# A change to a kernel

A Trainium2 kernel in raw Bass. Each change is traced through the code before it is run; then its result is given, and at the end why.

## The inputs

From the reference program:

~~~python
D_MODEL = 1024
BATCH = 1
SEQ = 512
DEPTH = 2
GRID_W = 64
CTX_LEN = 256
D_MIX = D_MODEL
D_RWKV = D_MIX // 4
RWKV_HEAD_DIM = 64
RWKV_HEADS = D_RWKV // RWKV_HEAD_DIM
DECAY_LORA = 64
ICL_LORA = 64
D_CONV = D_MIX // 4
CONV_WIDTH = 3
D_ATTN = D_MIX // 2
DIFF_HEAD_DIM = 64
DIFF_V_DIM = 2 * DIFF_HEAD_DIM
DIFF_HEADS = D_ATTN // DIFF_V_DIM
Q_BLOCK = 128
ROPE_THETA = 10000.0
ROPE_AXIS_DIM = DIFF_HEAD_DIM // 2
NORM_EPS = 1e-6
RWKV_GN_EPS = 64e-5
IN_SPLITS = (D_RWKV, D_RWKV, D_RWKV, DECAY_LORA, DECAY_LORA, ICL_LORA, ICL_LORA, D_RWKV,
             D_CONV, D_CONV, D_CONV, D_CONV,
             D_ATTN, D_ATTN, D_ATTN, D_ATTN)
D_IN = 4 * D_RWKV + 2 * DECAY_LORA + 2 * ICL_LORA + 4 * D_CONV + 4 * D_ATTN
CHUNK = 64
N_LEFT_CHUNKS = 8
BAND = (N_LEFT_CHUNKS + 1) * CHUNK
HEAD_DIM = 64
N_HEADS_A = 8
N_HEADS_B = 8
A_W = N_HEADS_A * HEAD_DIM
B_W = N_HEADS_B * HEAD_DIM
MIX_W = A_W + B_W
REL_CLIP = 256
LRU_WIDTH = D_MODEL
LRU_BLOCKS = 4
CONV_WIDTH_2 = 4
def setup_inputs(seed=0):
    out = dict(first_inputs(seed))
    for name, value in second_inputs(seed + 1).items():
        if name != "x":
            out[name + "_2"] = value
    return out
def setup_inputs(seed=0):
    import zlib
    import numpy as np
    out = dict(_drawn_inputs(seed))
    spreads = {}
    factors = {'rwkv_w_up': 5.761,
     'rwkv_ln_g': 3.906,
     'rwkv_ln_b': 30.235,
     'diff_subln_g': 2.734,
     'rg_b_a_2': 58.555,
     'rg_b_i_2': 27.394}
    for name, (base, spread) in spreads.items():
        noise = np.random.default_rng([zlib.crc32(name.encode()), seed]).standard_normal(out[name].shape)
        drawn = base * np.exp(spread * noise) if base else spread * noise
        out[name] = __import__('jax').numpy.asarray(drawn.astype(out[name].dtype))
    for name, factor in factors.items():
        out[name] = (out[name] * factor).astype(out[name].dtype)
    return out
~~~

## The kernel

This version passes the check below. Parts that the changes do not touch are left out, as marked.

~~~python
import math
from contextlib import ExitStack
import numpy as np
import concourse.bass as bass
from concourse import mybir
ALU = mybir.AluOpType
ACT = mybir.ActivationFunctionType
AXX = mybir.AxisListType.X
F32 = mybir.dt.float32
F32R = mybir.dt.float32r
P = 128
D = 1024
NB = D // P
SEQ, CTX = 512, 256
TOK = SEQ + CTX
# ... lines 16 to 31 left out
    at, out = start, {}
# ... lines 33 to 36 left out
LROW, LROWS = row_table(LAYER_VECS)
B2ROW, B2ROWS = row_table(BLOCK2_VECS)
def constant_columns():
    cols, parts = {}, []
    def put(name, a):
        cols[name] = (sum(p.shape[1] for p in parts), a.shape[1])
        parts.append(a.astype(np.float32))
# ... lines 44 to 50 left out
    for d in range(2):
        before = t[:, None] < s[None, :] if d == 0 else t[:, None] > s[None, :]
# ... lines 53 to 60 left out
    put("reset", np.tile((np.arange(TOK) % CH != 0), (P, 1)))
# ... lines 62 to 72 left out
def build_program(nc, t, out):
    with ExitStack() as ctx:
        base = (nc.sbuf_base + 63) // 64 * 64
        here = [base]
        def place(name, shape, dt=F32, at=None):
            size = int(np.prod(shape[1:])) * 4
            off = here[0] if at is None else at
            if at is None:
                here[0] += (size + 63) // 64 * 64
            return nc.alloc_sbuf_tensor_at(name, [int(x) for x in shape], dt, offset=off)
        xT = place("xT", [P, NB, TOK])
        at_h = here[0]
        hhi = place("hhi", [P, NB, TOK], F32R)
        hlo = place("hlo", [P, NB, TOK], F32R)
        wraw = place("wraw", [P, 2, 8, P])
        at_whi1 = here[0] + 8 * P * 4
        whi = place("whi", [P, 2, 8, P], F32R)
        at_wlo1 = here[0] + 8 * P * 4
# ... lines 91 to 101 stand in the diff
        at_a = here[0]
        arena_size = nc.sbuf_usable_end - at_a
        def arena(name, shape, dt=F32, off=0):
            size = int(np.prod(shape[1:])) * 4
            assert off + size <= arena_size, (name, off + size, arena_size)
            return place(name, shape, dt, at=at_a + off)
        def arena2(name, shape, dt=F32, off=0):
            size = int(np.prod(shape[1:])) * 4
            assert off + size <= 2 * NB * TOK * 4, (name, off + size)
            return place(name, shape, dt, at=at_h + off)
        K1 = 1024
        def kview(w):
            return w.rearrange("(k p) n -> p k n", p=P)
# ... lines 115 to 118 left out
        PW = [ctx.enter_context(nc.psum_tensor(f"PW{i}", [P, 1024], F32)) for i in range(4)]
        def bank(i):
            return PW[i // 2][:, (i % 2) * 512:(i % 2) * 512 + 512]
        sems = {}
        def S(name):
            if name not in sems:
                sems[name] = ctx.enter_context(nc.semaphore(name))
            return sems[name]
        totals = {}
        class Signal:
            def __init__(self, name, total):
                self.sem, self.base = S(name), totals.get(name, 0)
# ... lines 131 to 135 left out
        def add_stage(name, body, iters, ntok, rhs, outs):
            st = dict(name=name, body=body, iters=iters, ntok=ntok, rhs=rhs, outs=outs, U=len(body), no=len(outs))
            if stages:
                l = stages[-1]
                st["g0"], st["o0"] = l["g0"] + l["U"] * l["iters"], l["o0"] + l["no"] * l["iters"]
                l["next"] = body[0]
            else:
                st["g0"], st["o0"] = 0, 0
            st["next"] = None
            assert st["U"] % 2 == 0 and st["no"] % 2 == 0
            stages.append(st)
            return st
        def plain(name, w, col, nblk, ntok, rhs, evac):
            v = kview(w)
            body = [(v, 0, 8, col + P * j, 2 * P, j, True, True) for j in range(2)]
            return add_stage(name, body, nblk // 2, ntok, rhs, [("act", evac)] * 2)
# ... lines 152 to 165 left out
        def wait_pos(eng, sem, value):
            if not isinstance(value, int) or value > 0:
                eng.wait_ge(sem, value)
        def sp_stage(sp, st):
            def do(i, last):
                for u, (v, k0, kb, c0, cstep, o, first, fin) in enumerate(st["body"]):
                    g = i * st["U"] + (st["g0"] + u)
                    wait_pos(sp, S("w_split"), g - 1)
                    sp.dma_start(wraw[:, u % 2, 0:kb, :], v[:, k0:k0 + kb, bass.ds(i * cstep + c0, P)]) \
                        .then_inc(S(f"w_landed{u % 2}"), 16)
            run_turns(sp, st, do)
        def hi_part(act, i, st, u, desc):
            g = i * st["U"] + (st["g0"] + u)
            slot = u % 2
            act.wait_ge(S(f"w_landed{slot}"), (i * (st["U"] // 2) + (st["g0"] // 2 + u // 2)) * 16 + 16)
            wait_pos(act, S("w_used"), g - 1)
            kb = desc[2]
            act.activation(whi[:, slot, 0:kb, :], wraw[:, slot, 0:kb, :], ACT.Copy).then_inc(S("w_hi"), 1)
        def lo_part(dve, i, st, u, desc):
            g = i * st["U"] + (st["g0"] + u)
            slot = u % 2
            dve.wait_ge(S("w_hi"), g + 1)
            kb = desc[2]
            dve.tensor_tensor(wlo[:, slot, 0:kb, :], wraw[:, slot, 0:kb, :], whi[:, slot, 0:kb, :].bitcast(F32),
                              ALU.subtract).then_inc(S("w_split"), 1)
        def split_and_evac(eng, which, part, st):
            def do(i, last):
                for u, desc in enumerate(st["body"]):
# ... lines 194 to 201 left out
                    if desc[7] and st["outs"][o][0] == which:
                        eng.wait_ge(S("w_used"), i * st["U"] + (st["g0"] + u + 1))
                        st["outs"][o][1](eng, i, o, PW[o % 2][:, 0:st["ntok"]]) \
                            .then_inc(S(f"evac_done{o % 2}"), 1)
# ... lines 206 to 208 left out
        def pe_stage(pe, st):
            def do(i, last):
                for u, (v, k0, kb, c0, cstep, o, first, fin) in enumerate(st["body"]):
                    g = i * st["U"] + (st["g0"] + u)
                    pe.wait_ge(S("w_split"), g + 1)
                    if first:
                        wait_pos(pe, S(f"evac_done{o % 2}"), i * (st["no"] // 2) + (st["o0"] // 2 + o // 2))
                    rhi, rlo = st["rhs"]
                    for s0, s1 in SEGS[st["ntok"]]:
                        acc = PW[o % 2][:, s0:s1]
                        for k in range(kb):
                            if "ready" in st and isinstance(i, int) and i == 0 and u == 0 and s0 == 0:
                                pe.wait_ge(*st["ready"](k))
                            a, b = first and k == 0, fin and k == kb - 1
                            pe.matmul(acc, whi[:, u % 2, k, :], rhi[:, k0 + k, s0:s1], start=a, stop=False)
                            pe.matmul(acc, wlo[:, u % 2, k, :], rhi[:, k0 + k, s0:s1], start=False, stop=False)
                            last_mm = pe.matmul(acc, whi[:, u % 2, k, :], rlo[:, k0 + k, s0:s1], start=False, stop=b)
                    last_mm.then_inc(S("w_used"), 1)
            run_turns(pe, st, do)
        phases = []
        def phase(name, **engines):
            phases.append(engines)
        def to(dest, func=ACT.Copy, ntok=None):
            def ev(eng, i, o, acc):
                n = acc.shape[1]
                d = dest[:, bass.ds(i * 2 + o, 1), 0:n].rearrange("p a n -> p (a n)")
# ... lines 235 to 240 stand in the diff
        lamp = arena("lamp", [P, 2, 2, 64], off=28 * K1)
        n_in = [0]
        def sp_inputs(sp):
            def load(dst, src):
                sp.dma_start(dst, src).then_inc(S("inputs"), 16)
                n_in[0] += 16
            for dst, src in ((const[:, :], t["const"]), (crow[0:8, :], t["c"][0].rearrange("(k p) -> k p", p=P)),
                             (crow[8:16, :], t["c_ctx"].rearrange("(k p) -> k p", p=P))):
                sp.dma_start(dst, src).then_inc(S("first_inputs"), 16)
# ... lines 250 to 279 left out
            for g in range(MSLOTS, MGROUPS):
                sp.wait_ge(S("mod_used"), g - MSLOTS + 1)
# ... lines 282 to 286 left out
        def load_mod(eng, g):
            src = kview(t["mod_w"][g // 6])[:, :, (g % 6) * 512:(g % 6) * 512 + 512]
            eng.dma_start(mslots[g % MSLOTS][:, :, :], src).then_inc(S(f"mod_landed{g % MSLOTS}"), 16)
        N_INPUTS = 2 + 12 * DEPTH + 9 + DEPTH
        def pe_inputs(pe):
# ... lines 292 to 308 left out
            for T in range(NT):
                if T >= 2:
                    pe.wait_ge(S("xT_ready"), T - 1)
                for b in range(NB):
                    ins = pe.transpose(PW[T % 2][:, b * P:(b + 1) * P], xtok[:, T, b * P:(b + 1) * P], ident)
                ins.then_inc(S("xT_turned"), 1)
            for g in range(MFIRST, MGROUPS):
                mod_group(g)
            pe.wait_ge(S("mod_rows"), MGROUPS)
            for b in range(4 * MGROUPS):
                ins = pe.transpose(bank(7)[:, 2 * b:2 * b + 2], mrow[0:2, b * P:(b + 1) * P], ident[0:2, 0:2])
            ins.then_inc(S("mod_turned"), 1)
# ... lines 321 to 326 stand in the diff
            for i, n in ((0, LROWS), (1, LROWS), (2, B2ROWS)):
                ins = dve.tensor_copy(VC[:, i, 0:n], bank(6)[:, i * P:i * P + n])
            ins.then_inc(S("VC_ready"), 1)
            for T in range(NT):
                dve.wait_ge(S("xT_turned"), T + 1)
                dve.tensor_copy(xT[:, :, T * P:(T + 1) * P], PW[T % 2][:, :].rearrange("p (b n) -> p b n", b=NB)) \
                   .then_inc(S("xT_ready"), 1)
# ... lines 334 to 336 left out
            dve.tensor_reduce(sm[:, 0:4], lamp[:].rearrange("p l a b -> p (l a) b"), AXX, ALU.add) \
               .then_inc(S("lam_sums"), 1)
            dve.wait_ge(S("lam_exps"), 1)
            for l in range(DEPTH):
                init = 0.8 - 0.6 * math.exp(-0.3 * l)
                dve.tensor_tensor(sm[:, 8 + l:9 + l], sm[:, 4 + 2 * l + 1:4 + 2 * l + 2],
                                  sm[:, 4 + 2 * l:4 + 2 * l + 1], ALU.subtract)
# ... lines 344 to 348 left out
            E, A, Q, R, Z = (ltmp[:, i, :] for i in range(5))
# ... lines 350 to 374 left out
        def act_inputs(act):
# ... lines 376 to 380 left out
            act.activation(cs[:, :, 1], bank(6)[:, 504:512], ACT.Silu).then_inc(S("silu_c"), 1)
# ... lines 382 to 389 left out
            act.activation(sm[:, 4:8], sm[:, 0:4], ACT.Exp).then_inc(S("lam_exps"), 1)
            act.activation(ltmp[:, 1, :], VC[:, 2, B2ROW["lam"]:B2ROW["lam"] + 8], ACT.Abs)
            act.drain()
            act.activation(ltmp[:, 0, :], ltmp[:, 1, :], ACT.Exp, scale=-1.0).then_inc(S("lam_exps"), 1)
# ... lines 394 to 397 left out
        def stream_phase(*sts, before=(), pe=None, dve=None, act=None):
            if before and "ready" in before[-1]:
                sts[0]["ready"] = before[-1]["ready"]
            def engine(which, stage, after):
                def run(e):
                    for part in before:
                        if which in part:
                            part[which](e)
                    for st in sts:
                        stage(e, st)
                    if after:
                        after(e)
                return run
            phase(sts[0]["name"], sp=lambda sp: [sp_stage(sp, st) for st in sts], pe=engine("pe", pe_stage, pe),
                  act=engine("act", lambda e, st: split_and_evac(e, "act", hi_part, st), act),
                  dve=engine("dve", lambda e, st: split_and_evac(e, "dve", lo_part, st), dve))
# ... lines 414 to 431 left out
        def squares_beside(name, m, place_at, make_stage):
# ... lines 433 to 435 left out
            def ev(eng, i, o, acc):
                w = acc.shape[1]
                if not isinstance(i, int) or i > 0:
                    eng.wait_ge(added.sem, i * 2 + (added.base + o - 1))
                eng.activation(ring[:, o, 0:w], acc, ACT.Square)
                d = m[:, bass.ds(i * 2 + o, 1), 0:w].rearrange("p a n -> p (a n)")
                return eng.activation(d, acc, ACT.Copy)
            st = make_stage(ev)
            def add(eng, i, o):
                w = st["ntok"]
                eng.wait_ge(S(f"evac_done{o % 2}"), i + (st["o0"] // 2 + 1))
                eng.tensor_tensor(total[:, 0:w], total[:, 0:w], ring[:, o, 0:w], ALU.add)
                eng.drain().then_inc(added.sem, 1)
            st["after"] = add
            def zero(v):
# ... lines 451 to 457 left out
        def post_norm(name, m, total, ntok, gcol):
            segs = SEGS[ntok]
            _, root, rstd, tmp = norm_buffers("post" + name)
            summed, rooted, xnew = (Signal(f"post_{n_}", c) for n_, c in (("summed", 1), ("rooted", 1), ("x", NB)))
# ... lines 462 to 466 left out
            def pe(e):
                for s0, s1 in segs:
                    ins = e.matmul(PW[2][:, s0:s1], ones, total[:, s0:s1], start=True, stop=True)
                ins.then_inc(summed.sem, 1)
            def dve(v):
                v.wait_ge(rooted.sem, rooted.at(1))
                for b in range(NB):
                    for s, (s0, s1) in enumerate(segs):
                        v.scalar_tensor_tensor(out=tmp[:, b % 2, s0:s1], in0=m[:, b, s0:s1], scalar=gcol(b, s),
                                               in1=rstd[:, s0:s1], op0=ALU.mult, op1=ALU.mult)
                    if b:
                        v.tensor_tensor(xT[:, b - 1, 0:ntok], xT[:, b - 1, 0:ntok], tmp[:, (b - 1) % 2, 0:ntok], ALU.add) \
                         .then_inc(xnew.sem, 1)
                    v.drain()
                v.tensor_tensor(xT[:, NB - 1, 0:ntok], xT[:, NB - 1, 0:ntok], tmp[:, (NB - 1) % 2, 0:ntok], ALU.add) \
# ... lines 482 to 489 stand in the diff
                Signal(f"pre_{n_}", c) for n_, c in (("squares", NB), ("summed", NB), ("rooted", 1),
                                                     ("scaled", NB), ("rounded", NB), ("low", NB)))
            def act(a):
                a.preload_act_table_set("natural_log_exp_and_others")
                for b in range(NB):
                    if xnew:
                        a.wait_ge(xnew.sem, xnew.at(b + 1))
                    if b >= 2:
                        a.wait_ge(summed.sem, summed.at(b - 1))
                    a.activation(sq[:, b % 2, 0:ntok], xT[:, b, 0:ntok], ACT.Square).then_inc(made.sem, 1)
                a.wait_ge(summed.sem, summed.at(NB))
                inverse_root(a, rstd[:, 0:ntok], root[:, 0:ntok], PW[3][:, 0:ntok], D, epsc[:, 0:1]) \
                    .then_inc(rooted.sem, 1)
# ... lines 503 to 509 stand in the diff
                    e.wait_ge(made.sem, made.at(b + 1))
                    for s0, s1 in segs:
                        ins = e.matmul(PW[3][:, s0:s1], ones, sq[:, b % 2, s0:s1], start=b == 0, stop=b == NB - 1)
                    ins.then_inc(summed.sem, 1)
            def dve(v):
# ... lines 515 to 522 stand in the diff
                    if b >= 2:
                        v.drain()
                    for s, (s0, s1) in enumerate(segs):
                        ins = v.scalar_tensor_tensor(out=tmp[:, b % 2, s0:s1], in0=xT[:, b, s0:s1], scalar=gcol(b, s),
                                                     in1=rstd[:, s0:s1], op0=ALU.mult, op1=ALU.mult)
                    ins.then_inc(scaled.sem, 1)
                    if b:
                        low(b - 1)
                low(NB - 1)
            return dict(pe=pe, act=act, dve=dve, ready=lambda k: (low_done.sem, low_done.at(k + 1)))
        def split_mix(ntok):
            hr, low_done = Signal("mix_rounded", NB), Signal("mix_low", NB)
            def act(a):
                for b in range(NB):
                    a.activation(hhi[:, b, 0:ntok], mix[:, b, 0:ntok], ACT.Copy).then_inc(hr.sem, 1)
            def dve(v):
                for b in range(NB):
                    v.wait_ge(hr.sem, hr.at(b + 1))
                    v.tensor_tensor(hlo[:, b, 0:ntok], mix[:, b, 0:ntok], hhi[:, b, 0:ntok].bitcast(F32),
                                    ALU.subtract).then_inc(low_done.sem, 1)
            return dict(act=act, dve=dve, ready=lambda k: (low_done.sem, low_done.at(k + 1)))
# ... lines 544 to 575 left out
        def attention(l, full):
# ... lines 577 to 590 left out
            def pe_v(e):
                e.wait_ge(S("evac_done0"), (vs["o0"] + 4) // 2)
                e.wait_ge(S("evac_done1"), (vs["o0"] + 4) // 2)
# ... lines 594 to 599 left out
            def act_v(a):
                for T in range(NT):
                    a.wait_ge(vtu.sem, vtu.at(T + 1))
                    a.activation(vtok[:, T, :], bank(4 + T % 2), ACT.Copy).then_inc(vts.sem, 1)
            def rope(x, sts):
                def turn_head(v, h):
                    v.wait_ge(S(f"evac_done{h % 2}"), sts["o0"] // 2 + h // 2 + 1)
# ... lines 607 to 635 left out
            scale = 64 ** -0.5
            osb = place(f"aosb{l}", [P, 3, 512], at=at_mix)
            def pe_scores(e, i):
                h, qt, c0, kt0, nk = steps[i]
                for j in range(2):
# ... lines 641 to 643 left out
                    for s0 in range(0, width, 512):
                        s1 = min(width, s0 + 512)
# ... lines 646 to 680 left out
            def act_attn(a):
                a.preload_act_table_set("natural_log_exp_and_others")
                for i in range(ns + 3):
                    if i < ns:
# ... lines 685 to 687 left out
                        for j in range(2):
                            a.wait_ge(mx.sem, mx.at(2 * i + j + 1))
                            a.activation(pr(i, j, nk * P), PW[j][:, 0:nk * P], ACT.Exp, scale=scale,
                                         bias=st[:, 2 + j:3 + j], accum_out=st[:, 4 + j:5 + j]).then_inc(ex.sem, 1)
                    if 1 <= i <= ns:
# ... lines 693 to 698 left out
                        a.activation(AT[:, 0:nk, qq:qq + P], PW[2][:, 0:nk * P].rearrange("p (a b) -> p a b", b=P),
                                     ACT.Copy).then_inc(at.sem, 1)
                    if i - 2 in fin_at:
# ... lines 702 to 706 left out
                        a.activation(osb[:, 0, 0:w], bank(6)[:, 0:w], ACT.Copy).then_inc(osq.sem, 1)
# ... lines 708 to 714 left out
            def dve_attn(v):
# ... lines 716 to 723 left out
                for i in range(ns + 3):
                    if i < ns:
# ... lines 726 to 739 left out
                        v.scalar_tensor_tensor(out=pr(i, 0, w), in0=pr(i, 0, w), scalar=st[:, 6:7],
                                               in1=pr(i, 1, w), op0=ALU.mult, op1=ALU.add).then_inc(cb_.sem, 1)
# ... lines 742 to 744 left out
        def rwkv(l, full):
            n = TOK if full else SEQ
            w_in = t["w_in"][l]
            col = lambda name, i: VC[:, l, LROW[name] + i:LROW[name] + i + 1]
# ... lines 749 to 753 left out
            kk = arena(f"kk{l}", [P, 2, TOK], off=30 * K1)
# ... lines 755 to 760 left out
            AR = arena2(f"AR{l}", [P, 2, 2, 3, P], off=24 * K1)
# ... lines 762 to 816 left out
            def act_prep(a):
                i = 0
                for kind in range(2):
                    for d in range(2):
                        for hp in range(2):
                            a.wait_ge(up.sem, up.at(i + 1))
                            dst = (cm, icl)[kind][:, d, hp, :]
                            a.activation(dst, PW[i % 2][:, 0:TOK], ACT.Sigmoid,
                                         bias=col(("w0", "a0")[kind], 2 * d + hp)).then_inc(upe.sem, 1)
                            i += 1
                for hp in range(2):
                    a.wait_ge(s_kksum.sem, s_kksum.at(hp + 1))
                    a.activation(t2[:, hp, :], PW[hp][:, 0:TOK], ACT.Sqrt).then_inc(s_kkroot.sem, 1)
            def dve_prep(v):
# ... lines 831 to 833 left out
                for hp in range(2):
                    v.tensor_tensor(t1[:, hp, :], kk[:, hp, :], kk[:, hp, :], ALU.mult).then_inc(lnorm.sem, 1)
# ... lines 836 to 860 left out
            order = [[4, 5, 0, 1, 2, 3], [5, 4, 3, 2, 1, 0]]
# ... lines 862 to 882 left out
            def act_exps(a, j):
                if j:
                    a.wait_ge(sem["tK"], value("tK", j - 1, 1))
                for d in range(2):
# ... lines 887 to 889 left out
                    a.activation(BK[:, d, :, 0, :], cum[:, d, :, s], ACT.Exp, scale=-1.0).then_inc(sem["exps"], 1)
            def act_batch(a, j):
# ... lines 892 to 895 left out
                a.activation(AW[:, :, 0, :], v4(4), ACT.Copy).then_inc(sem["aw"], 1)
                a.wait_ge(sem["tB"], value("tB", j, 1))
                a.activation(MB[:, :, 2, :], v4(5), ACT.Copy).then_inc(sem["bh"], 1)
# ... lines 899 to 908 left out
            def pool_batch(g, j):
                for d in range(2):
                    s = tiles(j)[d]
                    A, R = AR[:, d, :, 0, :], AR[:, d, :, 1 + j % 2, :]
# ... lines 913 to 1043 left out
            def pe_batch(e, j):
# ... lines 1045 to 1114 left out
                for half in range(2):
                    for d in range(2):
                        for hp, e_, pi, dh, re, rp in units(d):
                            if pi == half:
                                a = (2 * d + hp) * CH
                                vv = vtok[rp, T[d], (2 * hp + e_) * CH:(2 * hp + e_ + 1) * CH]
                                acc = bank(2 + pi)[re, a:a + CH]
                                e.matmul(acc, MB[rp, dh, 2, :], AW[rp, dh, 0, :], start=True, stop=False)
                                ins = e.matmul(acc, MK[rp, dh, 0, :], vv, start=False, stop=True)
                                if has_y(j):
                                    acc = bank(2 + pi)[re, 4 * CH + a:5 * CH + a]
# ... lines 1126 to 1146 left out
            def dve_scan(v):
                v.memset(ST[:], 0.0)
                v.drain()
                for j in range(NBATCH):
                    dve_batch(v, j)
# ... lines 1152 to 1166 left out
            rs = arena2(f"rs{l}", [P, 2, TOK], off=18 * K1)
            ro = Signal("readout_sums", 3)
            rd = Signal("readout_terms", 2)
            ra = Signal("readout_root", 2)
            segs = SEGS[n]
            def pe_read(e):
# ... lines 1173 to 1176 left out
                e.wait_ge(rd.sem, rd.at(1))
# ... lines 1178 to 1181 left out
                e.wait_ge(rd.sem, rd.at(2))
# ... lines 1183 to 1191 left out
            def dve_read(v):
# ... lines 1193 to 1204 left out
                ins.then_inc(rd.sem, 1)
# ... lines 1206 to 1210 left out
                v.tensor_tensor(ysq[:, :, 0:n], yc[:, :, 0:n], yc[:, :, 0:n], ALU.mult).then_inc(rd.sem, 1)
# ... lines 1212 to 1227 left out
        before = []
        in_arena = lambda name, shape, off: arena(name, shape, off=48 * K1 + off)
        for l in range(DEPTH):
# ... lines 1231 to 1237 left out
            st, total, zero = squares_beside(f"{l}", m, in_arena,
                                             lambda ev: plain(f"wout{l}", t["w_out"][l], 0, 8, n, (hhi, hlo), ev))
            stream_phase(st, before=[zero, split_mix(n)])
            before = [post_norm(f"{l}", m, total, n, v(2))]
        zero_shift = epsc[:, 2:3]
        b2 = lambda name, base=0: (lambda b, s: VC[:, 2, B2ROW[name] + base + b:B2ROW[name] + base + b + 1])
        noshift = lambda b, s: zero_shift
        LR = SEQ + 127
        revd = nc.dram_tensor("rel_bias_reversed", (8, P, LR), F32, kind="Internal").ap()
        def attn2(part, before=()):
# ... lines 1248 to 1255 left out
            bias = arena(f"bias2{nm}", [P, 8, SEQ], off=40 * K1)
            rb = arena(f"rb2{nm}", [8, 513], off=56 * K1)
            rev = arena(f"rev2{nm}", [8, LR + 1], off=59 * K1)
            c0 = 1536 * part
# ... lines 1260 to 1263 left out
            def pe_v(e):
                e.wait_ge(S("evac_done0"), (vs["o0"] + 4) // 2)
                e.wait_ge(S("evac_done1"), (vs["o0"] + 4) // 2)
# ... lines 1267 to 1272 left out
            def act_v(a):
                for T in range(4):
                    a.wait_ge(vtu.sem, vtu.at(T + 1))
                    a.activation(vtok[:, T, :], bank(4 + T % 2), ACT.Copy).then_inc(vts.sem, 1)
            if part == 0:
                def pool_bias(pool):
                    pool.wait_ge(S("phase_end"), 3 * phase_of["bias"])
                    pool.wait_ge(*before[-1]["ready"](NB - 1))
# ... lines 1281 to 1288 left out
                    pool.dma_start(bias[:, :, :], src).then_inc(S("bias_tile"), 16)
                    pool.wait_ge(S("bias_tile"), 16)
                    pool.memset(bias[0:64, :, 448:512], -1e30).then_inc(S("bias_ready"), 1)
# ... lines 1292 to 1297 left out
            scale = 64 ** -0.5
# ... lines 1299 to 1332 left out
            def act_out(a, pair):
                a.activation(mix[:, 4 * part + pair, 0:SEQ], bank(4 + pair % 2), ACT.Copy).then_inc(sg["out"], 1)
# ... lines 1335 to 1383 left out
            else:
# ... lines 1385 to 1388 left out
                def act_main(a):
                    a.preload_act_table_set("natural_log_exp_and_others")
                    def soft(i):
# ... lines 1392 to 1400 left out
                        a.activation(L[:, i % 2, 0:N], L[:, i % 2, 0:N], ACT.Ln, bias=1.0).then_inc(sg["l"], 1)
                    soft(0)
                    for i, (h, qt) in enumerate(steps):
# ... lines 1404 to 1411 left out
                        a.activation(W[:, i % 4, 0:N], CS[:, i % 2, 0:N], ACT.Exp).then_inc(sg["exps"], 1)
# ... lines 1413 to 1451 left out
        def ffn(l, post):
# ... lines 1453 to 1457 left out
            def ev_gate(eng, i, o, acc):
                eng.wait_ge(S("evac_done1"), i + evac_base(st_gu))
# ... lines 1460 to 1462 left out
            def ev_up(eng, i, o, acc):
                eng.wait_ge(S("evac_done0"), i + (evac_base(st_gu) + 1))
                eng.tensor_tensor(gb[:, 1, :], gb[:, 0, :], acc, ALU.mult)
                eng.drain()
                hi = fhi[:, bass.ds(i, 1), :].rearrange("p a n -> p (a n)")
                eng.tensor_copy(hi, gb[:, 1, :])
                eng.drain()
                lo = flo[:, bass.ds(i, 1), :].rearrange("p a n -> p (a n)")
                return eng.tensor_tensor(lo, gb[:, 1, :], hi.bitcast(F32), ALU.subtract)
            body = [(wg, 0, 8, 0, P, 0, True, True), (wu, 0, 8, 0, P, 1, True, True)]
            st_gu = add_stage(f"gateup{l}", body, FB, SEQ, (hhi, hlo), [("act", ev_gate), ("dve", ev_up)])
            stream_phase(st_gu, before=[post, pre_norm(f"ffn{l}", SEQ, b2("ffn_pre", 8 * l), noshift, post["xnew"])])
            m = arena2(f"mf{l}", [P, NB, SEQ])
            body = []
            for o in range(2):
                for k0, kb in ((0, 8), (8, 8), (16, 6)):
                    body.append((wd, k0, kb, o * P, 2 * P, o, k0 == 0, k0 == 16))
            in_arena2 = lambda name, shape, off: arena2(name, shape, off=16 * K1 + off)
            st, total, zero = squares_beside(f"f{l}", m, in_arena2, lambda ev: add_stage(
# ... lines 1482 to 1571 stand in the diff
        st, total, zero = squares_beside("b20", m0, in_arena, lambda ev: plain("wout2", t["attn_w_out_2"][0], 0, 8, SEQ,
# ... lines 1573 to 1583 stand in the diff
        def pe_out(e):
            for T in range(4):
                if T >= 2:
                    e.wait_ge(S("out_rows"), T - 1)
                for b in range(NB):
                    ins = e.transpose(PW[T % 2][:, b * P:(b + 1) * P], xT[:, b, T * P:(T + 1) * P], ident)
                ins.then_inc(S("out_turned"), 1)
        def dve_out(v):
# ... lines 1592 to 1594 left out
        def sp_out(sp):
            for T in range(4):
                sp.wait_ge(S("out_rows"), T + 1)
                sp.dma_start(out[0, T * P:(T + 1) * P, :], otok[:, T, :]).then_inc(S("out_stored"), 16)
            sp.wait_ge(S("out_stored"), 64)
        phase("output", sp=sp_out, pe=pe_out, dve=dve_out)
        def run(eng, which):
            for i, ph in enumerate(phases):
                if which in ph:
                    ph[which](eng)
                eng.drain().then_inc(S("phase_end"), 1)
                eng.wait_ge(S("phase_end"), 3 * (i + 1))
# ... lines 1607 to 1647 left out
~~~

## The check

Each version is built for the chip and then run in the instruction-level simulator with its race detector on. The run must end, and the outputs must be finite and agree with the reference within bounds. A version can fail by a data race, a semaphore race, a deadlock, NaN or inf, wrong values, a read of memory that it has not written, or a refusal by the build. The simulator fills memory that was never written with NaN and refuses most reads of bytes that still belong to an earlier tile.

## Change 1, to the kernel above

~~~diff
--- before.py
+++ after.py
@@ -91,11 +91,9 @@
         wlo = place("wlo", [P, 2, 8, P], F32R)
         const = place("const", [P, NCONST])
         VC = place("VC", [P, 3, P])
-        modT = place("modT", [P, 2, 24, 2])
-        cs = place("cs", [P, NB, 2])
         scl = place("scl", [P, 8, 16])
         sm = place("sm", [P, 64])
-        epsc = place("epsc", [P, 3])
+        epsc = place("epsc", [P, 4])
         ltmp = place("ltmp", [P, 8, 8])
         at_mix = here[0]
         mix = place("mix", [P, NB, TOK])
@@ -235,6 +233,8 @@
                 return eng.activation(d, acc, func)
             return ev
         xtok = arena("xtok", [P, NT, D])
+        modT = arena("modT", [P, 2, 24, 2], off=64 * K1)
+        cs = arena("cs", [P, NB, 2], off=64 * K1 + 512)
         VR = arena("VR", [P, 3, P], off=24 * K1)
         crow = arena("crow", [16, P], off=30 * K1)
         lamb = arena("lamb", [P, 2, 256], off=26 * K1)
@@ -321,6 +321,7 @@
         def dve_inputs(dve):
             dve.memset(epsc[:, 0:1], EPS)
             dve.memset(epsc[:, 2:3], 0.0)
+            dve.memset(epsc[:, 3:4], 1e-37)
             dve.memset(epsc[:, 1:2], GN_EPS)
             dve.wait_ge(S("inputs"), 16 * N_INPUTS)
             dve.wait_ge(S("vec_cols"), 1)
@@ -482,8 +483,9 @@
                  .then_inc(xnew.sem, 1)
                 v.drain()
             return dict(pe=pe, act=act, dve=dve, xnew=xnew)
-        def pre_norm(name, ntok, gcol, shift, xnew=None):
+        def pre_norm(name, ntok, gcol, shift, xnew=None, into=None):
             segs = SEGS[ntok]
+            to_hi, to_lo = into or (hhi, hlo)
             ns = len(segs)
             sq, root, rstd, tmp = norm_buffers("pre" + name)
             made, summed, rooted, scaled, rounded, low_done = (
@@ -503,7 +505,7 @@
                 for b in range(NB):
                     a.wait_ge(scaled.sem, scaled.at(b + 1))
                     for s, (s0, s1) in enumerate(segs):
-                        ins = a.activation(hhi[:, b, s0:s1], tmp[:, b % 2, s0:s1], ACT.Identity, bias=shift(b, s))
+                        ins = a.activation(to_hi[:, b, s0:s1], tmp[:, b % 2, s0:s1], ACT.Identity, bias=shift(b, s))
                     ins.then_inc(rounded.sem, 1)
             def pe(e):
                 for b in range(NB):
@@ -515,8 +517,8 @@
                 def low(b):
                     v.wait_ge(rounded.sem, rounded.at(b + 1))
                     for s, (s0, s1) in enumerate(segs):
-                        ins = v.scalar_tensor_tensor(out=hlo[:, b, s0:s1], in0=tmp[:, b % 2, s0:s1], scalar=shift(b, s),
-                                                     in1=hhi[:, b, s0:s1].bitcast(F32), op0=ALU.add, op1=ALU.subtract)
+                        ins = v.scalar_tensor_tensor(out=to_lo[:, b, s0:s1], in0=tmp[:, b % 2, s0:s1], scalar=shift(b, s),
+                                                     in1=to_hi[:, b, s0:s1].bitcast(F32), op0=ALU.add, op1=ALU.subtract)
                     ins.then_inc(low_done.sem, 1)
                 v.wait_ge(rooted.sem, rooted.at(1))
                 for b in range(NB):
@@ -1482,90 +1484,204 @@
                 f"down{l}", body, NB // 2, SEQ, (fhi, flo), [("act", ev)] * 2))
             stream_phase(st, before=[zero])
             return post_norm(f"ffn{l}", m, total, SEQ, b2("ffn_post", 8 * l))
-        def recurrent(before):
-            w = t["rg_w_in_2"][0]
-            gate = arena("rggate", [P, NB, SEQ])
-            xr = arena("rgx", [P, NB, SEQ], off=16 * K1)
-            xc = arena("rgxc", [P, NB, SEQ], off=32 * K1)
-            gs = plain("rggate", w, 0, 8, SEQ, (hhi, hlo), to(gate, ACT.Gelu_apprx_tanh))
-            xs = plain("rgxr", w, 1024, 8, SEQ, (hhi, hlo), to(xr))
-            stream_phase(gs, xs, before=before)
-            wa = arena2("rgwa", [P, 8, 256])
-            wi = arena2("rgwi", [P, 8, 256], off=8 * K1)
-            WK = arena2("rgwork", [P, 2, 6, SEQ], off=16 * K1)
+        def recurrent(before, xnew):
+            w = kview(t["rg_w_in_2"][0])
+            h2 = (arena2("h3hi", [P, NB, SEQ], F32R), arena2("h3lo", [P, NB, SEQ], F32R, off=16 * K1))
+            wa = arena2("rgwa", [P, 8, 256], off=32 * K1)
+            wi = arena2("rgwi", [P, 8, 256], off=40 * K1)
+            here_at = lambda name, j, dt=F32: place(name, [P, NB, SEQ], dt, at=at_mix + 16 * j * K1)
+            xr, A, U, xc, gate, TH = (here_at(n_, j) for j, n_ in enumerate(("rgx", "rgA", "rgU", "rgxc", "rggate", "rgTH")))
+            mlo, mhi = here_at("mix3lo", 0, F32R), here_at("mix3hi", 1, F32R)
+            GELU_FROM = 14
+            xcr, gm, p1, lns, lnd, mul, hs, gel, gp, mh, ml = (S(f"rg_{n_}") for n_ in (
+                "xc", "mm", "gates", "logs", "logdiff", "mult", "hs", "gelu", "gated", "mixhi", "mixlo"))
             col = lambda name, i: VC[:, 2, B2ROW[name] + i:B2ROW[name] + i + 1]
+            body, outs = [], []
+            for u in range(16):
+                body.append((w, 0, 8, 1024 + P * u if u < 8 else P * (u - 8), 0, u, True, True))
+                def ev(eng, i, o, acc, u=u):
+                    if u < 8:
+                        return eng.activation(xr[:, u, :], acc, ACT.Copy)
+                    return eng.activation(gate[:, u - 8, :], acc, ACT.Copy if u < GELU_FROM else ACT.Gelu_apprx_tanh)
+                outs.append(("act", ev))
+            st = add_stage("rgxg", body, 1, SEQ, h2, outs)
+            g0, o0, nu = st["g0"], st["o0"], st["U"]
+            norm = pre_norm("mix1", SEQ, b2("mix_pre", 8), noshift, xnew, into=h2)
+            def evacuated(o):
+                return S(f"evac_done{o % 2}"), o0 // 2 + o // 2 + 1
+            def pe_units(e):
+                for u, (v, k0, kb, c0, cstep, o, first, fin) in enumerate(body):
+                    for kk in range(kb):
+                        if kk == 0:
+                            e.wait_ge(S("w_split"), g0 + u + 1)
+                            e.wait_ge(S(f"evac_done{o % 2}"), o0 // 2 + o // 2)
+                        if u == 0:
+                            e.wait_ge(*norm["ready"](kk))
+                        e.matmul(bank(o % 2), whi[:, u % 2, kk, :], h2[0][:, kk, :], start=kk == 0, stop=False)
+                        e.matmul(bank(o % 2), wlo[:, u % 2, kk, :], h2[0][:, kk, :], start=False, stop=False)
+                        ins = e.matmul(bank(o % 2), whi[:, u % 2, kk, :], h2[1][:, kk, :], start=False, stop=kk == kb - 1)
+                        if kk == kb - 1:
+                            ins.then_inc(S("w_used"), 1)
+                        yield
+            def act_units(a):
+                def evac(u):
+                    a.wait_ge(S("w_used"), g0 + u + 1)
+                    outs[u][1](a, 0, u, bank(u % 2)).then_inc(S(f"evac_done{u % 2}"), 1)
+                for u in range(nu):
+                    for kk in range(8):
+                        if kk == 0 and u:
+                            evac(u - 1)
+                        if kk == 1:
+                            hi_part(a, 0, st, u + 1, body[u + 1] if u + 1 < nu else st["next"])
+                        yield
+                evac(nu - 1)
+                yield
+            def dve_units(v):
+                for u in range(nu):
+                    for kk in range(8):
+                        if kk == 2:
+                            lo_part(v, 0, st, u + 1, body[u + 1] if u + 1 < nu else st["next"])
+                        yield
+            def dve_conv(v, pair):
+                for b in (2 * pair, 2 * pair + 1):
+                    v.wait_ge(*evacuated(b))
+                    v.tensor_scalar(xc[:, b, :], xr[:, b, :], col("rg_conv_w", 24 + b), col("rg_conv_b", b),
+                                    ALU.mult, ALU.add)
+                for j in range(3):
+                    v.drain()
+                    sh = 3 - j
+                    for b in (2 * pair, 2 * pair + 1):
+                        v.scalar_tensor_tensor(out=xc[:, b, sh:SEQ], in0=xr[:, b, 0:SEQ - sh],
+                                               scalar=col("rg_conv_w", 8 * j + b), in1=xc[:, b, sh:SEQ],
+                                               op0=ALU.mult, op1=ALU.add)
+                v.drain().then_inc(xcr, 1)
+            def pe_gates(e, b):
+                n_, ob = b // 2, b % 2
+                e.wait_ge(S("rg_w"), 32)
+                e.wait_ge(xcr, n_ + 1)
+                if b >= 2:
+                    e.wait_ge(p1, b - 1)
+                for i, W_ in enumerate((wa, wi)):
+                    for k_ in range(2):
+                        ins = e.matmul(bank(2 + 2 * (b % 2) + i), W_[:, 2 * n_ + k_, ob * P:(ob + 1) * P],
+                                       xc[:, 2 * n_ + k_, :], start=k_ == 0, stop=k_ == 1)
+                ins.then_inc(gm, 1)
+            def act_gates(a, b):
+                a.wait_ge(gm, b + 1)
+                a.activation(A[:, b, :], bank(2 + 2 * (b % 2)), ACT.Sigmoid, bias=col("b_a", b))
+                a.activation(U[:, b, :], bank(3 + 2 * (b % 2)), ACT.Sigmoid, bias=col("b_i", b))
+                a.drain()
+                a.activation(TH[:, b, :], A[:, b, :], ACT.Tanh, scale=scl[:, 6, b:b + 1]).then_inc(p1, 1)
+            def dve_input(v, b):
+                v.wait_ge(p1, b + 1)
+                v.tensor_tensor(U[:, b, :], U[:, b, :], xc[:, b, :], ALU.mult)
+            def act_logs(a, b):
+                a.wait_ge(xcr, b // 2 + 1)
+                a.activation(xr[:, b, :], TH[:, b, :], ACT.Ln, scale=2.0, bias=epsc[:, 3:4])
+                a.activation(A[:, b, :], A[:, b, :], ACT.Exp, scale=scl[:, 6, 8 + b:9 + b])
+                a.drain()
+                a.activation(TH[:, b, :], TH[:, b, :], ACT.Ln, bias=1.0).then_inc(lns, 1)
+            def dve_logs(v, b):
+                v.wait_ge(lns, b + 1)
+                v.tensor_tensor(TH[:, b, :], xr[:, b, :], TH[:, b, :], ALU.subtract).then_inc(lnd, 1)
+            def act_mult(a, b):
+                a.wait_ge(lnd, b + 1)
+                a.activation(TH[:, b, :], TH[:, b, :], ACT.Exp, scale=0.5).then_inc(mul, 1)
+            def dve_scan(v, b):
+                v.wait_ge(mul, b + 1)
+                v.tensor_tensor(U[:, b, :], U[:, b, :], TH[:, b, :], ALU.mult)
+                v.drain()
+                v.tensor_tensor_scan(TH[:, b, :], A[:, b, :], U[:, b, :], 0.0, ALU.mult, ALU.add).then_inc(hs, 1)
+            def act_gelu(a, b):
+                a.wait_ge(*evacuated(8 + b))
+                a.activation(gate[:, b, :], gate[:, b, :], ACT.Gelu_apprx_tanh).then_inc(gel, 1)
+            def dve_gated(v, b):
+                if 8 + b < GELU_FROM:
+                    v.wait_ge(gel, b + 1)
+                else:
+                    v.wait_ge(*evacuated(8 + b))
+                v.drain()
+                v.tensor_tensor(TH[:, b, :], TH[:, b, :], gate[:, b, :], ALU.mult).then_inc(gp, 1)
+            def act_mixhi(a, b):
+                a.wait_ge(gp, b + 1)
+                a.activation(mhi[:, b, :], TH[:, b, :], ACT.Copy).then_inc(mh, 1)
+            def dve_mixlo(v, b):
+                v.wait_ge(mh, b + 1)
+                v.tensor_tensor(mlo[:, b, :], TH[:, b, :], mhi[:, b, :].bitcast(F32), ALU.subtract).then_inc(ml, 1)
+            beside = {}
+            def put(at, *names):
+                beside.setdefault(at, []).extend(names)
+            for pair in range(4):
+                put(16 * pair + 19, ("conv", pair))
+            for b, at in enumerate((29, 33, 45, 49, 76, 81, 86, 91)):
+                put(at, ("gates", b))
+                put(at + 2, ("input", b))
+            for first, at in ((0, 53), (4, 94)):
+                for j in range(4):
+                    put(at + 4 * j, ("logs", first + j))
+                    put(at + 4 * j + 2, ("mult", first + j))
+            put(119, *[("gelu", b) for b in range(6)])
+            for b in range(6):
+                put(121 + b, ("gated", b))
+                put(122 + b, ("mix", b))
+            order = []
+            for u in range(nu):
+                for c in range(8):
+                    order.append(("unit", u))
+                    order += beside.get(8 * u + c, [])
+            order += [("unit", nu), ("gated", 6), ("mix", 6), ("gated", 7), ("mix", 7)]
+            def pe_program(e):
+                for part in before + [norm]:
+                    part["pe"](e)
+                dense = pe_units(e)
+                for name, b in order:
+                    if name == "unit":
+                        next(dense, None)
+                    elif name == "gates":
+                        pe_gates(e, b)
+            def act_program(a):
+                for part in before + [norm]:
+                    part["act"](a)
+                dense = act_units(a)
+                for name, b in order:
+                    if name == "unit":
+                        next(dense, None)
+                    elif name == "gates":
+                        act_gates(a, b)
+                    elif name == "logs":
+                        act_logs(a, b)
+                    elif name == "mult":
+                        act_mult(a, b)
+                    elif name == "gelu":
+                        act_gelu(a, b)
+                    elif name == "mix":
+                        act_mixhi(a, b)
+            def dve_program(v):
+                for part in before + [norm]:
+                    part["dve"](v)
+                dense = dve_units(v)
+                for name, b in order:
+                    if name == "unit":
+                        next(dense, None)
+                    elif name == "conv":
+                        dve_conv(v, b)
+                    elif name == "input":
+                        dve_input(v, b)
+                    elif name == "logs":
+                        dve_logs(v, b)
+                    elif name == "mult":
+                        dve_scan(v, b)
+                    elif name == "gated":
+                        dve_gated(v, b)
+                    elif name == "mix":
+                        dve_mixlo(v, b)
             def pool_w(pool):
                 pool.wait_ge(S("phase_end"), 3 * phase_of["rg"])
                 pool.dma_start(wa[:], t["rg_w_a_2"][0].rearrange("n (k p) j -> p (n k) j", p=P)).then_inc(S("rg_w"), 16)
                 pool.dma_start(wi[:], t["rg_w_i_2"][0].rearrange("n (k p) j -> p (n k) j", p=P)).then_inc(S("rg_w"), 16)
-            xcr, gm, ga, rd, rs = S("rg_xc"), S("rg_mm"), S("rg_act"), S("rg_dve"), S("rg_sqrt")
-            def dve_conv(v):
-                def conv_pair(pair):
-                    for b in (2 * pair, 2 * pair + 1):
-                        v.tensor_scalar(xc[:, b, :], xr[:, b, :], col("rg_conv_w", 24 + b), col("rg_conv_b", b),
-                                        ALU.mult, ALU.add)
-                    for j in range(3):
-                        v.drain()
-                        sh = 3 - j
-                        for b in (2 * pair, 2 * pair + 1):
-                            v.scalar_tensor_tensor(out=xc[:, b, sh:SEQ], in0=xr[:, b, 0:SEQ - sh],
-                                                   scalar=col("rg_conv_w", 8 * j + b), in1=xc[:, b, sh:SEQ],
-                                                   op0=ALU.mult, op1=ALU.add)
-                    v.drain().then_inc(xcr, 1)
-                conv_pair(0)
-                for b in range(NB):
-                    if b % 2 == 0 and b // 2 + 1 < NB // 2:
-                        conv_pair(b // 2 + 1)
-                    wk = WK[:, b % 2]
-                    A, TH, U, MU, I = (wk[:, i, :] for i in range(5))
-                    v.wait_ge(ga, b + 1)
-                    v.tensor_scalar(MU, TH, 1.0, None, ALU.add)
-                    v.drain()
-                    v.reciprocal(MU, MU)
-                    v.drain()
-                    v.scalar_tensor_tensor(out=MU, in0=TH, scalar=2.0, in1=MU, op0=ALU.mult, op1=ALU.mult) \
-                     .then_inc(rd, 1)
-                    v.tensor_tensor(U, I, xc[:, b, :], ALU.mult)
-                    v.drain()
-                    v.wait_ge(rs, b + 1)
-                    v.tensor_tensor(U, U, MU, ALU.mult)
-                    v.drain()
-                    v.tensor_tensor_scan(TH, A, U, 0.0, ALU.mult, ALU.add)
-                    v.drain()
-                    v.tensor_tensor(mix[:, b, 0:SEQ], TH, gate[:, b, :], ALU.mult).then_inc(rd, 1)
-            def pe_g(e):
-                e.wait_ge(S("rg_w"), 32)
-                for b in range(NB):
-                    n_, ob = b // 2, b % 2
-                    e.wait_ge(xcr, n_ + 1)
-                    if b >= 2:
-                        e.wait_ge(ga, b - 1)
-                    for i, W_ in enumerate((wa, wi)):
-                        for k_ in range(2):
-                            ins = e.matmul(bank(2 * (b % 2) + i), W_[:, 2 * n_ + k_, ob * P:(ob + 1) * P],
-                                           xc[:, 2 * n_ + k_, :], start=k_ == 0, stop=k_ == 1)
-                    ins.then_inc(gm, 1)
-            def act_g(a):
-                def root(b):
-                    wk = WK[:, b % 2]
-                    a.wait_ge(rd, 2 * b + 1)
-                    a.activation(wk[:, 3, :], wk[:, 3, :], ACT.Sqrt).then_inc(rs, 1)
-                for b in range(NB):
-                    wk = WK[:, b % 2]
-                    A, TH, U, MU, I, Rr = (wk[:, i, :] for i in range(6))
-                    a.wait_ge(gm, b + 1)
-                    if b >= 2:
-                        a.wait_ge(rd, 2 * (b - 1))
-                    a.activation(Rr, bank(2 * (b % 2)), ACT.Sigmoid, bias=col("b_a", b))
-                    a.activation(I, bank(2 * (b % 2) + 1), ACT.Sigmoid, bias=col("b_i", b))
-                    a.drain()
-                    a.activation(A, Rr, ACT.Exp, scale=scl[:, 6, 8 + b:9 + b])
-                    a.activation(TH, Rr, ACT.Tanh, scale=scl[:, 6, b:b + 1]).then_inc(ga, 1)
-                    if b:
-                        root(b - 1)
-                root(NB - 1)
             phase_of["rg"] = len(phases)
-            phase("rg gates", pool=pool_w, pe=pe_g, act=act_g, dve=dve_conv)
+            phase("rg", pool=pool_w, sp=lambda sp: sp_stage(sp, st), pe=pe_program, act=act_program, dve=dve_program)
+            return mhi, mlo
         attn2(0, before + [pre_norm("mix0", SEQ, b2("mix_pre"), noshift, before[0]["xnew"])])
         attn2(1)
         m0 = arena("mo0", [P, NB, SEQ])
@@ -1573,11 +1689,11 @@
                                                                                (hhi, hlo), ev))
         stream_phase(st, before=[zero, split_mix(SEQ)])
         last = ffn(0, post_norm("mix0", m0, total, SEQ, b2("mix_post")))
-        recurrent([last, pre_norm("mix1", SEQ, b2("mix_pre", 8), noshift, last["xnew"])])
-        m1 = arena("mo1", [P, NB, SEQ])
+        mixed = recurrent([last], last["xnew"])
+        m1 = arena("mo1", [P, NB, SEQ], off=24 * K1)
         st, total, zero = squares_beside("b21", m1, in_arena, lambda ev: plain("wout3", t["rg_w_out_2"][0], 0, 8, SEQ,
-                                                                               (hhi, hlo), ev))
-        stream_phase(st, before=[zero, split_mix(SEQ)])
+                                                                               mixed, ev))
+        stream_phase(st, before=[zero])
         last = ffn(1, post_norm("mix1", m1, total, SEQ, b2("mix_post", 8)))
         phase("last norm", **{e: last[e] for e in ("pe", "act", "dve")})
         otok = arena("otok", [P, 4, D])
~~~

### Trace

1. The hunks in order.
 - `modT` and `cs` leave the fixed area; `epsc` grows to 4 columns.
 - `modT` and `cs` go to the arena at 64 KiB and 64 KiB + 512.
 - A memset of `epsc[:, 3:4]` to 1e-37 is added.
 - `pre_norm` gains `into`, replacing `hhi`/`hlo` by `to_hi`/`to_lo`.
 - `recurrent` becomes one phase "rg": one 16-unit stage, dense matmuls in banks 0 and 1, gates in banks 2 to 5, six 16 KiB buffers from `at_mix`, eleven `rg_` semaphores, sqrt replaced by Ln/Exp.
 - `m1` moves to arena 24 KiB; `wout3` reads `mixed`; its `split_mix` goes.

2. Space. `at_a = here[0]` follows `mix` directly, so `at_a` is `at_mix` + 24576. `here_at` reaches `at_mix` + 98304, that is, 72 KiB of arena. `NCONST` is left out, so the total cannot be formed. Moving `modT` (384 bytes) and `cs` (64) frees 448 bytes, and `epsc` still rounds to 64. In `arena2`, h3hi is 0–16 KiB, h3lo 16–32, `wa` 32–40, `wi` 40–48, which ends at 49152 = 2·8·768·4, exactly the assert's limit. That part closes.

3. `modT` and `cs` in the arena. Does a later phase read `modT` after the arena is reused? The shown uses are in the input phase. `scl` is [P, 8, 16] and row 6 holds the recurrent columns, so rows 0–5 fit three vectors for each of two layers, matching `v(2)`. The reading lines are left out, as are the offsets of `mslots` and `mrow`. `xtok` ends at 24 KiB and `crow` starts at 30 KiB, clear of 64 KiB. This stays a residual doubt, not a finding.

4. `pre_norm` into h3hi/h3lo. `mf0` sits at `arena2` 0–16 KiB and its sum after 16 KiB, and `post_norm` reads both in this same phase. Can h3hi overwrite `m` early? ScalarE writes h3hi after `scaled.at(b + 1)`, which DVE increments only after its whole `post_norm` part, drains included. `total` is read by PE before `summed`, hence before `rooted`, on which DVE waits. h3lo is written by DVE later still. Closed.

5. Pool DMA into 32–48 KiB. It waits `phase_end` ≥ 3·`phase_of["rg"]`, so the `hlo` reads of `gateup0` are over. The sum and ring of `squares_beside` start at 16 KiB; their exact offsets are left out, but a [P, 2, ...] ring and one row total at most about 9 KiB. `pe_gates` waits `rg_w` ≥ 32, the full count of both DMAs.

6. Weight pipeline. `add_stage` sets the previous stage's `next` to `body[0]`, so unit 0 is split before "rg". Unit u needs `w_split` ≥ g0+u+1.
 - u=0: already met.
 - u=1: ScalarE does `hi_part(1)` at chunk 1 and DVE `lo_part(1)` at chunk 2, PE needs it at chunk 8. `hi_part` waits `w_used` ≥ g0, met.
 - u=8: `hi_part(8)` at chunk 57 wants `w_used` ≥ g0+7; evac(6) at chunk 56 already waited for that.
 - u=15: `hi_part(16)` with `st["next"]`, wout3's first unit, at chunk 121. SP loads it after `w_split` ≥ g0+15, which `lo_part(14)` gives. No cycle.
 The generator makes 128 yields, then the 129th `next` runs `evac(15)` through `("unit", nu)`.

7. PSUM. Dense units use `bank(o % 2)`, banks 0 and 1; PE waits `evac_done{o%2}` ≥ o0//2 + o//2, so u=2 waits for evac(0). Could gate matmuls between two chunks clear an open accumulation? The Trainium skill's PSUM page says a `first_mm` clears the bits of its own bank only; gates use banks 2–5. Gate b=2 reuses banks 2,3 after `p1` ≥ 1, whose Tanh follows a drain of both sigmoids. `PW[2]` (banks 4,5) from `post_norm` was read before `rooted`, and everything here follows that. `PW[3]` is not reused. Closed.

8. Conv and gate order. Evac(2p+1) is at chunk 16p+16 and conv p at 16p+19. Gates 0,1 at 29,33 follow conv 0 (19); 2,3 at 45,49 follow conv 1 (35); 4,5 at 76,81 follow conv 2 (51); 6,7 at 86,91 follow conv 3 (67). PE, ScalarE and DVE walk one `order`, and every wait among them points to earlier work, or within one entry goes one way, as `lns` and `mul` do.

9. Same-engine hazards. `dve_input(b)` writes U without a drain and `dve_scan(b)` reads it. For b=0, conv 1 (35) drains between 31 and 55. For b=4 there is none between 78 and 96. Is U[4] stale? `dve_logs(4)` increments `lnd` on completion, ScalarE waits for it and increments `mul`, and DVE waits `mul` ≥ 5. The PSUM page states strict FIFO for the VectorE queue and that engine-attached increments fire on completion, and the round trip leaves a semaphore wait between. This closes, though it rests on an increment covering earlier work of its own engine, as `ring` under `evac_done` also does.
 On ScalarE, TH[b] from Tanh is read by Ln in `act_logs(b)`. For b=3 the drain inside logs(0) intervenes; for b=7 the one in logs(4); for b=4 that of gates(5). The in-place Ln of TH follows a drain.

10. Overlays. xr[b] is overwritten by Ln after `xcr` ≥ b//2+1; conv's increment is on a drain. mhi[b] lies on A[b]: the last reader is the scan, before `gp`, for which `act_mixhi` waits. mlo[b] lies on xr[b]: the last reader is `dve_logs(b)`, earlier on DVE with drains between. xr's first write, evac(0), waits for unit 0, which needed `low_done` 8, so any norm buffer there is dead.

11. Gelu. evac(13) is at 112, the six in-place gelus at 119, each waiting for its own copy through `evacuated(8 + b)`. Blocks 6 and 7 get Gelu in their evac (u ≥ 14); `dve_gated` waits `evacuated(14)` (act at 120) and `evacuated(15)` (after the last unit). `gp`, `mh` count b=0..7 in order. `hs` and `ml` have no waiter in the phase; the barrier covers `wout3`'s reads.

12. Arithmetic. With t = tanh(y), sqrt(2t/(1+t)) = exp(0.5·(ln(2t) − ln(1+t))), the old value. If t=0, Ln gives about −85, and Exp(−42.6) is about 3e-19: finite and negligible. 1e-37 is a normal fp32. Column 3 is memset in the input phase, long before. A becomes Exp(scale·r) after Tanh has read r. Operands are per-partition scalars in SBUF, legal.

13. `wout3`: rhs mhi/mlo at `at_mix` 0–32 KiB; `m1` at `at_mix` + 48 to 64 KiB; sums from 72 KiB. No overlap. `o0` and `g0` advance by 16, `before[-1]` without `ready` skips that wait, and the barrier replaces it.

14. Weighing. No printed line shows a fault. What remains is arena space and the unseen `modT` readers. The riskiest new access is DVE's read of U[4] in `dve_scan`, closed by `v.wait_ge(mul, b + 1)` behind the `lnd` chain. The forecast is a pass.

Verdict before the run: it passes the check (chance of passing: 77 in 100).

### Result

The version passed the check. It also gave the right result on a Trainium2 chip.

## Why change 1 passed

A near version failed with a data race:

~~~text
RaceCondition: Single-core race (core 0)
READ(rggate_238) without proper synchronization with prior op WRITE(rggate_238) which is Activation instruction #1195, but this READ is only synchronized with Activation instructions through #1193.
Prior Instruction I-17414 : ACT Activation wait:S[w_used]>=198 out=[dt.float32@rggate_238_set+2560:[[4096, 128], [1, 512]]] in=[dt.float32@PW0_set+512:[[1024, 128], [1, 512]], 0, 1, 0] func=ActivationFunctionType.Copy  update:S[evac_done1]++1
[cut]
~~~

From that version to this one (the hunks that bear on the fault; 2 others are left out):

~~~diff
--- before.py
+++ after.py
@@ -1595,4 +1594,5 @@
                 v.tensor_tensor_scan(TH[:, b, :], A[:, b, :], U[:, b, :], 0.0, ALU.mult, ALU.add).then_inc(hs, 1)
             def act_gelu(a, b):
+                a.wait_ge(*evacuated(8 + b))
                 a.activation(gate[:, b, :], gate[:, b, :], ACT.Gelu_apprx_tanh).then_inc(gel, 1)
             def dve_gated(v, b):
~~~

The easiest place to break is the in-place GELU on ScalarE. `evac(13)` at chunk 112 copies PSUM into `gate[:, 5, :]`, and `act_gelu` rereads that row at chunk 119 on the same engine, with no ScalarE drain between. What keeps it right is `a.wait_ge(*evacuated(8 + b))`: for b=5 it waits for `evac_done1` to reach `o0 // 2 + 7`, the increment carried by that copy.

The near version lacked this line. Its message names a write at `rggate_238_set+2560`, and 2560 / 512 = 5, so block 5. The source `PW0_set+512` is bank 1 and the update is `evac_done1`, which fits u=13; `w_used` ≥ 198 is then g0 + 14. The READ is cut from the message; it is likely `act_gelu` for b=5, since the DVE product of that block waits for `gel`.

The rule comes from the message and the passing code: an earlier ScalarE write counts as ordered only through a wait or a drain that covers it. The Trainium skill's VectorE page agrees in kind: same-engine read-after-write between consecutive instructions without a semaphore read stale, a ScalarE accumulator output among its cases. The exact copy-then-GELU pair without the wait on a chip: not run.

The trace in hindsight. The forecast was right. Step 11 decided it: "each waiting for its own copy through `evacuated(8 + b)`" is the line whose absence raced in the near version. 

Step 14 called U[4] in `dve_scan` the riskiest access; the runs show the GELU reread as the place that broke, while the `lnd` to `mul` chain of step 9 recounts correctly.

Step 3 rested on left-out readers of `modT` and a guess at the rows of `scl`; step 2 could not total the arena; step 5 used unseen ring offsets. The pass settles these for the simulator, and the separate chip run gave the right result.

To carry over. When a rewrite makes an engine reread in place what the same engine stored a few instructions earlier, find the semaphore wait or drain that covers that exact store; queue order alone was reported as a race here.
